# Rework of the first feed-forward start-up, the shared reciprocal-root refinement, and the final norm and output write

A Trainium2 kernel in Tile, reviewed for correctness before it was run.

## The reference

~~~python
import jax, jax.numpy as jnp
from jax import lax
import numpy as np
D_MODEL = 1024
BATCH = 1
SEQ = 1024
DEPTH = 1
MIX_WIDTH = D_MODEL
POOL_WIDTH = MIX_WIDTH // 2
POOL_WINDOWS = (2, 4, 8, 16)
N_POOL_GROUPS = len(POOL_WINDOWS)
POOL_GROUP_DIM = POOL_WIDTH // N_POOL_GROUPS
RET_WIDTH = MIX_WIDTH - POOL_WIDTH
RET_HEADS = 4
RET_HEAD_DIM = RET_WIDTH // RET_HEADS
RET_CHUNK = 128
ROPE_BASE = 10000.0
IN_WIDTH = POOL_WIDTH + 4 * RET_WIDTH
D_FF = 2816
EPS = 1e-6
kernel_name = "macaron_pool_retention_hybrid"
def rmsnorm(x, gain):
    xf = x.astype(jnp.float32)
    y = xf * lax.rsqrt(jnp.mean(xf * xf, axis=-1, keepdims=True) + EPS)
    return (y * gain.astype(jnp.float32)).astype(x.dtype)
def swiglu(x, w1, w3, w2):
    return (jax.nn.silu(x @ w1) * (x @ w3)) @ w2
def pool_mixer(u, pool_w, pool_scale):
    B, S, _ = u.shape
    ug = u.reshape(B, S, N_POOL_GROUPS, POOL_GROUP_DIM)
    t = jnp.arange(1, S + 1, dtype=jnp.float32)
    outs = []
    for gi, w in enumerate(POOL_WINDOWS):
        xg = ug[:, :, gi, :]
        cs = lax.cumsum(xg.astype(jnp.float32), axis=1)
        csp = jnp.pad(cs, ((0, 0), (w, 0), (0, 0)))
        window_sum = csp[:, w:, :] - csp[:, :S, :]
        count = jnp.minimum(t, float(w))[None, :, None]
        pooled = (window_sum / count).astype(u.dtype) - xg
        outs.append(pooled @ pool_w[gi])
    return jnp.concatenate(outs, axis=-1) * pool_scale
def rope_tables(S, D):
    inv_freq = 1.0 / (ROPE_BASE ** (jnp.arange(0, D, 2, dtype=jnp.float32) / D))
    ang = jnp.arange(S, dtype=jnp.float32)[:, None] * inv_freq[None, :]
    return jnp.cos(ang), jnp.sin(ang)
def apply_rope(t, cos, sin):
    t1, t2 = jnp.split(t, 2, axis=-1)
    c = cos[None, :, None, :]
    s = sin[None, :, None, :]
    return jnp.concatenate([t1 * c - t2 * s, t1 * s + t2 * c], axis=-1)
def retention(q, k, v, g, gain):
    B, S, _ = q.shape
    H, D, C = RET_HEADS, RET_HEAD_DIM, RET_CHUNK
    NC = S // C
    dt = q.dtype
    def heads(t):
        return t.astype(jnp.float32).reshape(B, S, H, D)
    cos, sin = rope_tables(S, D)
    qh = apply_rope(heads(q), cos, sin)
    kh = apply_rope(heads(k), cos, sin) * (D ** -0.5)
    vh = heads(v)
    def chunks(t):
        return t.reshape(B, NC, C, H, D).transpose(0, 3, 1, 2, 4)
    qc, kc, vc = chunks(qh), chunks(kh), chunks(vh)
    log_gamma = jnp.log1p(-jnp.exp2(-5.0 - jnp.arange(H, dtype=jnp.float32)))
    pos = jnp.arange(C, dtype=jnp.float32)
    rel = pos[:, None] - pos[None, :]
    intra_decay = jnp.where(rel[None] >= 0,
                            jnp.exp(log_gamma[:, None, None] * jnp.maximum(rel, 0.0)[None]),
                            0.0)
    scores = jnp.einsum('bhncd,bhnsd->bhncs', qc, kc) * intra_decay[None, :, None]
    o_intra = jnp.einsum('bhncs,bhnse->bhnce', scores, vc)
    k_tail = jnp.exp(log_gamma[:, None] * (C - 1 - pos)[None, :])
    kv = jnp.einsum('bhnsd,bhnse->nbhde', kc * k_tail[None, :, None, :, None], vc)
    chunk_decay = jnp.exp(log_gamma * C)[None, :, None, None]
    def step(R, kv_n):
        return chunk_decay * R + kv_n, R
    _, R_prev = lax.scan(step, jnp.zeros((B, H, D, D), jnp.float32), kv)
    q_head = jnp.exp(log_gamma[:, None] * (pos + 1.0)[None, :])
    o_cross = jnp.einsum('bhncd,nbhde->bhnce', qc * q_head[None, :, None, :, None], R_prev)
    o = (o_intra + o_cross).transpose(0, 2, 3, 1, 4).reshape(B, S, H, D)
    o = o * lax.rsqrt(jnp.mean(o * o, axis=-1, keepdims=True) + EPS)
    o = o.reshape(B, S, H * D) * gain.astype(jnp.float32)
    return (jax.nn.silu(g.astype(jnp.float32)) * o).astype(dt)
def setup_inputs(seed: int = 0) -> dict:
    key = jax.random.key(seed)
    ks = jax.random.split(key, 20)
    f32 = jnp.float32
    def nrm(k, shape, fan_in):
        return jax.random.normal(k, shape, f32) * (fan_in ** -0.5)
    def gain(k, shape):
        return 1.0 + 0.05 * jax.random.normal(k, shape, f32)
    L = DEPTH
    return {
        "x": jax.random.normal(ks[0], (BATCH, SEQ, D_MODEL), f32),
        "ffn1_norm": gain(ks[1], (L, D_MODEL)),
        "ffn1_w1": nrm(ks[2], (L, D_MODEL, D_FF), D_MODEL),
        "ffn1_w3": nrm(ks[3], (L, D_MODEL, D_FF), D_MODEL),
        "ffn1_w2": nrm(ks[4], (L, D_FF, D_MODEL), D_FF),
        "mix_norm": gain(ks[5], (L, D_MODEL)),
        "w_in": nrm(ks[6], (L, D_MODEL, IN_WIDTH), D_MODEL),
        "pool_w": nrm(ks[7], (L, N_POOL_GROUPS, POOL_GROUP_DIM, POOL_GROUP_DIM), POOL_GROUP_DIM),
        "pool_scale": gain(ks[8], (L, POOL_WIDTH)),
        "ret_norm": gain(ks[9], (L, RET_WIDTH)),
        "w_out": nrm(ks[10], (L, MIX_WIDTH, D_MODEL), MIX_WIDTH),
        "ffn2_norm": gain(ks[11], (L, D_MODEL)),
        "ffn2_w1": nrm(ks[12], (L, D_MODEL, D_FF), D_MODEL),
        "ffn2_w3": nrm(ks[13], (L, D_MODEL, D_FF), D_MODEL),
        "ffn2_w2": nrm(ks[14], (L, D_FF, D_MODEL), D_FF),
        "final_norm": gain(ks[15], (D_MODEL,)),
    }
def reference(x, ffn1_norm, ffn1_w1, ffn1_w3, ffn1_w2, mix_norm, w_in, pool_w, pool_scale,
              ret_norm, w_out, ffn2_norm, ffn2_w1, ffn2_w3, ffn2_w2, final_norm):
    h = x
    for l in range(DEPTH):
        h = h + 0.5 * swiglu(rmsnorm(h, ffn1_norm[l]), ffn1_w1[l], ffn1_w3[l], ffn1_w2[l])
        u = rmsnorm(h, mix_norm[l])
        proj = u @ w_in[l]
        u_pool, q, k, v, g = jnp.split(
            proj, [POOL_WIDTH, POOL_WIDTH + RET_WIDTH, POOL_WIDTH + 2 * RET_WIDTH,
                   POOL_WIDTH + 3 * RET_WIDTH], axis=-1)
        a = pool_mixer(u_pool, pool_w[l], pool_scale[l])
        b = retention(q, k, v, g, ret_norm[l])
        h = h + jnp.concatenate([a, b], axis=-1) @ w_out[l]
        h = h + 0.5 * swiglu(rmsnorm(h, ffn2_norm[l]), ffn2_w1[l], ffn2_w3[l], ffn2_w2[l])
    return rmsnorm(h, final_norm)
_drawn_inputs = setup_inputs
def setup_inputs(seed=0):
    import zlib
    import numpy as np
    out = dict(_drawn_inputs(seed))
    spreads = {}
    factors = {'ret_norm': 3.411, 'ffn2_norm': 3.474}
    for name, (base, spread) in spreads.items():
        noise = np.random.default_rng([zlib.crc32(name.encode()), seed]).standard_normal(out[name].shape)
        drawn = base * np.exp(spread * noise) if base else spread * noise
        out[name] = __import__('jax').numpy.asarray(drawn.astype(out[name].dtype))
    for name, factor in factors.items():
        out[name] = (out[name] * factor).astype(out[name].dtype)
    return out
~~~

## The kernel before

This version passed the check below.

Parts that the change does not touch are left out, as marked.

~~~python
from collections import deque
from contextlib import ExitStack
from itertools import chain
import concourse.bass as bass
import concourse.tile as tile
from concourse import mybir
from concourse._compat import with_exitstack
F32 = mybir.dt.float32
F32R = mybir.dt.float32r
AF = mybir.ActivationFunctionType
ALU = mybir.AluOpType
PSUM = bass.MemoryType.PSUM
DRAM = bass.MemoryType.DRAM
P = 128
T = 1024
D = 1024
FF = 2816
NK = D // P
NF = FF // P
DECAY = [(1.0 - 2.0 ** (-5 - i)) ** (T // 2) for i in range(4)]
NP = NF // 2
HT = 512
EPS = 1e-6
HEADS = 4
WINDOWS = (2, 4, 8, 16)
U = 512
PAD = 16
SPARE = 32
LEAD = 4
AHEAD = 3
N_PLAIN = 3
STEPS = (
# ... lines 33 to 40 left out
TS = {"t2": 0, "t1": 1, "t4": 2, "t3": 3}
GS = {"t3": 0, "t1": 1, "t4": 2, "t2": 3}
BLOCKS = {"11": 0, "12": 1, "21": 2, "22": 3}
@with_exitstack
def block(ctx, tc, a):
    nc = tc.nc
    const = ctx.enter_context(tc.tile_pool(name="const", bufs=1))
    edge = ctx.enter_context(tc.tile_pool(name="edge", bufs=1, side="right"))
    nc.vector.memset(edge.tile([P, 248], F32, name="edge")[:, :1], 0.0)
    rp = ctx.enter_context(tc.tile_pool(name="rp", bufs=1))
    wp = ctx.enter_context(tc.tile_pool(name="wp", bufs=3))
    tp = ctx.enter_context(tc.tile_pool(name="tp", bufs=1))
    pp = ctx.enter_context(tc.tile_pool(name="pp", bufs=8, space=PSUM))
    dp = ctx.enter_context(tc.tile_pool(name="dp", bufs=1, space=DRAM))
    ones = const.tile([P, P], F32R, name="ones")
    raw = wp.tile([P, U], F32, name="raw", tag="raw")
    nc.vector.memset(raw[:, :P], 1.0)
    nc.scalar.copy(ones, raw[:, :P])
    cols = const.tile([P, 40], F32, name="cols")
    g_ffn1, g_mix, g_ffn2, g_fin = (cols[:, 8 * i:8 * i + 8] for i in range(4))
    g_ret, s_pool = cols[:, 32:36], cols[:, 36:40]
    invc = const.tile([P, 16], F32, name="invc")
    rcol = const.tile([P, NK], F32, name="rcol")
    nc.vector.memset(const.tile([P, SPARE], F32, name="spare")[:, :1], 0.0)
    def ps(n=HT):
        t = pp.tile([P, HT], F32, name="ps", tag="ps")
        return t[:, :n]
    def split(src, hi, lo):
        nc.scalar.copy(hi, src)
        nc.vector.tensor_tensor(out=lo, in0=src, in1=hi.bitcast(F32), op=ALU.subtract)
    def sub(out, x, y):
        nc.vector.tensor_tensor(out=out, in0=x, in1=y, op=ALU.subtract)
    early = {}
    def fetch(*key, into=None):
        if key not in early:
            raw = wp.tile([P, U], F32, name="raw", tag="raw")
            nc.sync.dma_start(out=raw, in_=a[key[0]][key[1:]])
            early[key] = into or tuple(wp.tile([P, U], F32R, name="w" + p, tag="w" + p) for p in "hl")
            split(raw, *early[key])
    def unit(*key, then=None):
# ... lines 81 to 83 left out
        return early.pop(key)
    def mm3(out, l, r, start, stop, chained=False):
        (lh, ll), (rh, rl) = l, r
        nc.tensor.matmul(out, lh, rh, start=start, stop=False, skip_group_check=chained)
        nc.tensor.matmul(out, ll, rh, start=False, stop=False, skip_group_check=chained)
        nc.tensor.matmul(out, lh, rl, start=False, stop=stop, skip_group_check=chained)
    def cut(pair, *idx):
        return tuple(x[idx] for x in pair)
    def blk(pair, i):
        return cut(pair, slice(None), slice(i * P, i * P + P))
    def halves(n=2):
        return [slice(i * T // n, (i + 1) * T // n) for i in range(n)]
    HV = halves()
    temps = [None]
    def short(tag, w, dt=F32):
        return temps[0](tag, dt)[:, :w]
    def rstd(r, n, eps=EPS):
        w = r.shape[-1]
        hi, lo = short("n0", w, F32R), short("n1", w, F32R)
        split(r, hi, lo)
        yield
        o = ps(w)
        nc.tensor.matmul(o, ones, hi, start=True, stop=False)
        nc.tensor.matmul(o, ones, lo, start=False, stop=True)
        yield from root(o, r, n, eps)
    def root(o, r, n, eps=EPS):
        w = r.shape[-1]
        v = short("n2", w)
        if eps is EPS:
            nc.vector.tensor_scalar(out=v, in0=o, scalar1=1.0 / n, scalar2=EPS, op0=ALU.mult, op1=ALU.add)
        else:
            nc.vector.scalar_tensor_tensor(out=v, in0=o, scalar=1.0 / n, in1=eps, op0=ALU.mult, op1=ALU.add)
        yield
        nc.scalar.activation(r, v, AF.Abs_reciprocal_sqrt)
        yield
        s = short("rs", w)
        nc.vector.tensor_tensor(out=s, in0=r, in1=r, op=ALU.mult)
        nc.vector.tensor_tensor(out=s, in0=s, in1=v, op=ALU.mult)
        nc.vector.tensor_scalar(out=s, in0=s, scalar1=-0.5, scalar2=1.5, op0=ALU.mult, op1=ALU.add)
        nc.vector.tensor_tensor(out=r, in0=r, in1=s, op=ALU.mult)
    class Norm:
        def __init__(self, sq):
            self.r = rp.tile([P, T], F32, name="r", tag="r")
            self.sq, self.n = sq, 0
        def add(self, x, sl, first, eng=None):
            w = sl.stop - sl.start
            if first:
                nc.scalar.activation(self.r[:, sl], x, AF.Square)
                return
            self.n += 1
            sq = self.sq(self.n)[:, :w]
            nc.scalar.activation(sq, x, AF.Square)
            (eng or nc.vector).tensor_tensor(out=self.r[:, sl], in0=self.r[:, sl], in1=sq, op=ALU.add)
        def finish(self, sl):
            for _ in rstd(self.r[:, sl], D):
                pass
        def last(self, x, sl, n):
            first = not hasattr(self, "o")
            if first:
                self.o = ps(sl.stop - sl.start)
                nc.tensor.matmul(self.o, ones.bitcast(F32), self.r[:, sl], start=True, stop=False)
            self.n += 1
            sq = self.sq(self.n)[:, :sl.stop - sl.start]
            nc.scalar.activation(sq, x, AF.Square)
            if not first:
                nc.tensor.matmul(self.o, ones.bitcast(F32), self.prev, start=False, stop=False)
            self.prev = sq
            if n == 0:
                nc.tensor.matmul(self.o, ones.bitcast(F32), sq, start=False, stop=True)
                for _ in root(self.o, self.r[:, sl], D):
                    pass
    def scale_split(x, gain, hi, lo):
        nc.scalar.activation(hi, x, AF.Copy, scale=gain)
        nc.vector.scalar_tensor_tensor(
            out=lo, in0=x, scalar=gain, in1=hi.bitcast(F32), op0=ALU.mult, op1=ALU.subtract
        )
    class Weights:
        def __init__(self, sets, into):
            self.into, self.pools = into, None
            self.units, self.tiles = [], []
            for n, (src, names) in enumerate(sets):
                at = len(self.units)
                if names is SEVEN:
                    src, i = src
                    for b, need in (("21", 0), ("11", 0), ("12", 1), ("22", 0)):
                        self.tiles.append(((n, b), at + need, a[src][i, BLOCKS[b]]))
                    self.units += [(n, name, False) for name in SEVEN]
                else:
                    for k, (i, b) in enumerate(names):
                        self.tiles.append(((n, i, b), at + k, a[src][i, BLOCKS[b]]))
                        self.units.append((n, (i, b), n == len(sets) - 1))
            self.last_at = at
            self.raw, self.ready, self.at, self.loaded = {}, {}, 0, 0
            self.n_raw = self.n_slot = 0
        def load(self, upto):
            while self.loaded < len(self.tiles) and self.tiles[self.loaded][1] <= upto:
                key, _, part = self.tiles[self.loaded]
                pool = wp if self.pools is None or self.n_raw % 5 < 3 else self.pools
                self.n_raw += self.pools is not None
                t = self.raw[key] = pool.tile([P, U], F32, name="raw", tag="raw")
                nc.sync.dma_start(out=t, in_=part)
                self.loaded += 1
        def slot(self, kept):
            if kept and self.into and self.at - self.last_at >= 4:
                return self.into(self.at - self.last_at - 4)
            pool = wp if self.pools is None or self.n_slot % 5 < 3 else self.pools
            self.n_slot += 1
            return tuple(pool.tile([P, U], F32R, name="w" + p, tag="w" + p) for p in "hl")
        def make(self):
            n, name, kept = self.units[self.at]
            self.load(self.at + AHEAD)
            key = (n, *name) if isinstance(name, tuple) else (n, name)
            split(self.raw[(n, "s2") if name == "s4" else key], *(pair := self.slot(kept)))
            self.ready[self.at] = pair
            if name in ("11", "12", "s2", "s1"):
                out, x, y = {"11": ("s1", "21", "22"), "12": ("s2", "s1", "11"), "s2": ("s3", "11", "21"),
                             "s1": ("s2", "s2", "12")}[name]
                if name != "s1":
                    self.raw[n, out] = self.pools.tile([P, U], F32, name="S", tag="S")
                nc.vector.tensor_tensor(out=self.raw[n, out], in0=self.raw[n, x], in1=self.raw[n, y], op=ALU.add)
            self.at += 1
        def upto(self, i):
            while self.at <= min(i, len(self.units) - 1):
                self.make()
    PLAIN4 = ("11", "21", "12", "22")
    INNER4 = ("11", "12", "21", "22")
    SEVEN = tuple(s[0] for s in STEPS)
    class Ffn:
        def __init__(self, name, fl, gain, last, into=None):
            self.fl, self.gain = fl, gain
            seq = [("up", i) for i in range(3)]
            for i in range(NP - 2):
# ... lines 216 to 224 left out
            self.w = Weights(sets, into)
            self.p, self.tt, self.todo, self.held, self.i = {}, {}, deque(), [], 0
        def ctile(self):
            return self.fl.tile([P, 3, HT], F32, name="c", tag="c")
        def otile(self, name="o", dt=F32):
            return self.fl.tile([P, 2, HT], dt, name=name, tag="o", bufs=6)
        def plain(self):
            for c in ("11", "21", "22"):
                self.p[c] = self.fl.tile([P, 2, 4, HT], F32R, name="p" + c, tag="p" + c)
            self.p["12"] = self.fl.tile([P, 2, 4, HT], F32R, name="p12", tag="gt")
        def part(self, c, j):
            if c in TS:
                return self.tt[j][:, 0, TS[c]], self.tt[j][:, 1, TS[c]]
            return self.p[c][:, 0, j], self.p[c][:, 1, j]
        def temps(self):
            f = {}
            def get(tag, dt):
                which = int(tag in ("n0", "n1"))
                if which not in f:
                    f[which] = self.otile("n", (F32, F32R)[which])
                return f[which][:, int(tag in ("n1", "rs"))]
            return get
        def signed(self, out, x, y):
            nc.vector.scalar_tensor_tensor(out=out, in0=x, scalar=-1.0, in1=y, op0=ALU.mult, op1=ALU.subtract)
        def scaled(self, j, load):
            x = self.xs[j] = []
            for dh in range(2):
                d = j + 4 * dh
                t = self.otile("xs")
                nc.scalar.activation(t, load(t, d), AF.Copy, scale=self.gain[:, d:d + 1])
                x.append(t)
        xs = {}
        def sums(self, j):
# ... lines 258 to 263 left out
            g = self.tt[j] = tp.tile([P, 2, 4, HT], F32R, name=f"t{j}", tag=f"t{j}")
            for i, t in enumerate(x):
                split(t, g[:, 0, 2 * i:2 * i + 2], g[:, 1, 2 * i:2 * i + 2])
        def next(self, lead=LEAD):
            self.w.upto(self.i)
            pair = self.w.ready.pop(self.i)
            self.i += 1
            return pair
        def after(self, lead=LEAD, n=1):
            self.w.upto(self.i - 1 + lead)
            for _ in range(n + (len(self.todo) > 3)):
                if self.todo:
                    self.todo.popleft()()
        def up_plain(self, fb, r, feed=None, hooks={}):
            acc = {}
            for s, b in enumerate((PLAIN4, INNER4, PLAIN4)[fb]):
                wu = self.next()
                w, kk = int(b[0]) - 1, int(b[1]) - 1
                if w not in acc:
                    acc[w] = [ps() for _ in HV]
                for k in range(4):
                    kb = 4 * kk + k
                    if feed:
                        feed(4 * s + k)
                    for h in range(2):
                        mm3(acc[w][h], blk(wu, k), self.part(f"{kk + 1}{h + 1}", k), kb == 0, kb == NK - 1)
                    if feed and s == 0 and k < 3:
                        self.w.upto(k + 1)
                if s in hooks:
                    hooks[s]()
                if not feed or s:
                    self.after(LEAD - (s < 2 if feed else 0))
            c, gq, at = self.ctile(), self.gq_of(fb), 2 * (fb % 2)
            def scaled(w):
                for h, sl in enumerate(HV):
                    nc.vector.tensor_tensor(out=gq[:, at + h] if w else c[:, h], in0=acc[w][h], in1=r[:, sl], op=ALU.mult)
            def mult():
                x = gq[:, at:at + 2]
                nc.vector.scalar_tensor_tensor(out=x, in0=x, scalar=-1.0, in1=c[:, 0:2], op0=ALU.mult, op1=ALU.mult)
            steps = [lambda: scaled(0), lambda: self.silu(c), lambda: scaled(1), mult]
            if self.normed:
                for step in steps:
                    step()
            self.gated(fb)
            if not self.normed:
                self.held = steps + self.held
        def silu(self, c):
            nc.scalar.activation(c[:, 0:2], c[:, 0:2], AF.Silu)
        def gq_of(self, fb):
            if fb % 2 == 0:
                self.gq = self.fl.tile([P, 4, HT], F32, name="gq", tag="gq")
            return self.gq
        def gated(self, fb):
            gq = self.gq
            n = fb // 2
            if n >= NP - 2:
                def room():
                    tag = ("gt", "p11")[n - NP + 2]
                    self.gl[n] = self.fl.tile([P, 2, 4, HT], F32R, name="gl", tag=tag)
                def two(at):
                    g = self.gl[n]
                    split(gq[:, at:at + 2], g[:, 0, at:at + 2], g[:, 1, at:at + 2])
                if fb % 2 == 0:
                    self.held = [lambda: (room(), two(0))]
                else:
                    self.todo.append(lambda: two(2))
                return
            def first():
                self.gt = self.fl.tile([P, 2, 4, HT], F32R, name="gt", tag="gt")
                self.gp = self.gpool.tile([P, 2, 3, HT], F32R, name="gp", tag="gp")
                split(gq[:, 0], self.gp[:, 0, 0], self.gp[:, 1, 0])
            def t1():
                sub(gq[:, 1], gq[:, 0], gq[:, 1])
                split(gq[:, 1], self.gt[:, 0, 1], self.gt[:, 1, 1])
            def second():
                split(gq[:, 2:4], self.gp[:, 0, 1:3], self.gp[:, 1, 1:3])
            def ts():
                self.signed(gq[:, 3], gq[:, 1], gq[:, 3])
                self.signed(gq[:, 0], gq[:, 3], gq[:, 0])
                self.signed(gq[:, 2], gq[:, 3], gq[:, 2])
            def whole():
                for i in (slice(2, 4), slice(0, 1)):
                    split(gq[:, i], self.gt[:, 0, i], self.gt[:, 1, i])
            if fb % 2 == 0:
                self.held = [first, t1]
            else:
                self.todo += [second, ts, whole]
        gl = {}
        normed = False
        def release(self):
            self.todo += self.held
            self.held = []
        def up(self, fb, r):
            banks, c, gq, at = {}, self.ctile(), self.gq_of(fb), 2 * (fb % 2)
            for name, part, b, opens in STEPS:
                wu = self.next()
# ... lines 360 to 385 left out
        def down(self):
# ... lines 387 to 391 left out
            for name, part, b, opens in STEPS:
# ... lines 393 to 403 left out
                for j in range(4):
# ... lines 405 to 409 left out
                    if final and j % 2:
                        to = hq[int(q[0]) - 1, int(q[1]) - 1, j - 1:j + 1].rearrange("j p t -> p j t")
                        nc.gpsimd.dma_start(out=to, in_=out[q][j // 2], accum_op=ALU.add)
                self.after()
        def last(self, runs, fill, done):
            y = [self.fl.tile([P, 4, 2, HT], F32, name="y", tag=t) for t in ("p21", "p22")]
            for hs in ([slice(0, 2)] if len(runs) == 1 else [slice(0, 1), slice(1, 2)]):
                for d in range(0, NK, 4 // (2 * (hs.stop - hs.start))):
                    n = 4 // (2 * (hs.stop - hs.start))
                    for h in range(hs.start, hs.stop):
                        nc.sync.dma_start(
                            out=y[d // 4][:, d % 4:d % 4 + n, h], in_=hq[d // 4, h, d % 4:d % 4 + n].rearrange("j p t -> p j t")
                        )
            self.y = y
            y = [y[d // 4][:, d % 4].rearrange("p h t -> p (h t)") for d in range(NK)]
            while self.todo:
                self.todo.popleft()()
            acc, kept = {}, {}
            def share(ri, d, n):
                if (n, d // 2) not in kept:
                    kept[n, d // 2] = self.next()
                    self.w.upto(self.i + LEAD - 2)
                wu = kept[n, d // 2]
                if (ri, d) not in acc:
                    acc[ri, d] = [ps(sl.stop - sl.start) for sl in runs[ri]]
                g = self.gl[NP - 2 + n]
                for o, sl in zip(acc[ri, d], runs[ri]):
                    h, at = sl.start // HT, slice(sl.start % HT, sl.start % HT + sl.stop - sl.start)
                    for f in range(2):
                        mm3(o, blk(wu, 2 * (d % 2) + f), (g[:, 0, 2 * f + h, at], g[:, 1, 2 * f + h, at]), n == f == 0, n == f == 1)
            def finish(ri, d):
                share(ri, d, 1)
                for o, sl in zip(acc.pop((ri, d)), runs[ri]):
                    nc.vector.scalar_tensor_tensor(
                        out=y[d][:, sl], in0=o, scalar=-0.5, in1=y[d][:, sl], op0=ALU.mult, op1=ALU.add
                    )
                done(y, d, ri)
            items = [(ri, d) for ri in range(len(runs)) for d in range(NK)]
            for it in items[:fill]:
                share(*it, 0)
# ... lines 450 to 454 left out
    def fl_pool(name):
        return tc.tile_pool(name=name, bufs=1, reuse_waits="tile")
    def wb_pool(name):
        return tc.tile_pool(name=name, bufs=2, reuse_waits="tile", side="right")
    class Extra:
        def __init__(self, pool):
            self.pool = pool
        def tile(self, shape, dt, name, tag):
            return self.pool.tile(shape, dt, name=name, tag=tag, bufs={"raw": 2, "S": 3}.get(tag, 2))
    hq = dp.tile([2, 2, 4, P, HT], F32, name="h_dram", tag="h_dram")
    flp = fl_pool("f1")
    fl = flp.__enter__()
    wbp = wb_pool("wb1")
    f1 = Ffn("f1", fl, g_ffn1, [(s, i) for s in range(4) for i in (NP - 2, NP - 1)])
    f1.w.pools = Extra(wbp.__enter__())
    gpp = fl_pool("gp1")
    f1.gpool = gpp.__enter__()
    nc.scalar.dma_start(out=cols, in_=a["cols"])
    nc.scalar.dma_start(out=invc, in_=a["invc"])
    f1.plain()
    temps[0] = f1.temps()
    n1 = Norm(None)
    sq1 = [f1.gpool.tile([P, 3, T], F32, name="sq", tag="gp"), fl.tile([P, 2, T], F32, name="sq", tag="gq")]
    sq1 = [sq1[i // 3][:, i % 3] for i in range(5)]
    two = [n1.r, f1.otile("r1").rearrange("p h t -> p (h t)")]
    xin = [tp.tile([P, 4, 2, HT], F32, name="x", tag=t) for t in ("t3", "t2")]
    xin = [xin[k // 4][:, k % 4] for k in range(NK)]
    def x_load(k):
        nc.sync.dma_start(out=xin[k], in_=a["x"][k // 4, :, k % 4].rearrange("h p t -> p h t"))
    nc.sync.dma_start(out=xin[0][:, 0], in_=a["x"][0, 0, 0])
    def feed1(step):
        if step == 0:
            return
        if step >= NK:
            square(step - NK)
            return
        for n in {1: (3,), 2: (4, 5), 3: (6, 7)}.get(step, ()):
            x_load(n)
        x_split(step)
    def square(k):
        x = xin[k].rearrange("p h t -> p (h t)")
        if k < 2:
            nc.scalar.activation(two[k], x, AF.Square)
        else:
            sq = sq1[k - 2] if k < 7 else f1.otile("sq").rearrange("p h t -> p (h t)")
            nc.scalar.activation(sq, x, AF.Square)
            nc.gpsimd.dma_start(out=two[k % 2], in_=sq, accum_op=ALU.add)
    def x_split(k):
        for h in range(2):
            scale_split(xin[k][:, h], g_ffn1[:, k:k + 1], *f1.part(f"{k // 4 + 1}{h + 1}", k % 4))
    def first_ups(f, r, feed, hooks):
        for fb in range(N_PLAIN):
            if f.normed:
                f.release()
            f.up_plain(fb, r, None if fb else feed, {s: h for s in range(4) if (h := hooks.get((fb, s)))})
    def finish_both(n, f):
        if n is n1:
            nc.vector.tensor_tensor(out=two[0], in0=two[0], in1=two[1], op=ALU.add)
        for sl in HV:
            temps[0] = f.temps()
            n.finish(sl)
        f.normed = True
        f.release()
    f1.w.upto(0)
    nc.sync.dma_start(out=xin[0][:, 1], in_=a["x"][0, 1, 0])
    x_load(1)
    x_load(2)
    x_split(0)
    def early_hooks(n, f, load, first=False):
        hooks = {(1, 1) if first else (0, 1): lambda: finish_both(n, f)}
        for j, at in enumerate(((0, 3), (1, 0), (1, 2), (1, 3)) if first else ((0, 2), (0, 3), (1, 0), (1, 1))):
            def hook(j=j):
                if first:
                    for d in range(3 * j, min(3 * j + 3, NK)):
                        tc.keep_in_program_order(nc.sync.dma_start(
                            out=hq[d // 4, :, d % 4].rearrange("h p t -> p h t"), in_=xin[d]
                        ))
                if j < 3:
                    f.scaled(j, load)
                if j == 2:
                    f.scaled(3, load)
                f.sums(j)
            hooks[at] = hook
        return hooks
    first_ups(f1, n1.r, feed1, early_hooks(n1, f1, lambda t, d: xin[d], True))
    def body(f, r):
        for kind, i in f.seq[N_PLAIN:]:
# ... lines 542 to 544 left out
            else:
                f.down()
    body(f1, n1.r)
    um, nm = [], [None]
    def done1(y, d, ri):
        if not um:
            for m in range(4):
                t = tp.tile([P, 2, 2, T], F32R, name=f"um{m}", tag=f"t{m}")
                um.extend((t[:, i, 0], t[:, i, 1]) for i in range(2))
            sq = fl.tile([P, 2, T], F32, name="sq", tag="gq")
            nm[0] = Norm(lambda n: sq[:, n % 2])
        nc.gpsimd.dma_start(out=hq[d // 4, :, d % 4].rearrange("h p t -> p h t"), in_=y[d].rearrange("p (h t) -> p h t", h=2))
        scale_split(y[d], g_mix[:, d:d + 1], um[d][0], um[d][1])
        nm[0].add(y[d], slice(0, T), d == 0)
        if d == 6:
            fetch("w_t", 3, 0)
    f1.release()
    f1.last([HV], 2, done1)
    gpp.__exit__(None, None, None)
    flp.__exit__(None, None, None)
    wbp.__exit__(None, None, None)
    u, r = um, nm[0].r
    cr = tc.tile_pool(name="cr", bufs=1, reuse_waits="tile", side="right")
    cpool = cr.__enter__()
    ma = tc.tile_pool(name="ma", bufs=1, reuse_waits="tile")
    pool = ma.__enter__()
    temps[0] = lambda tag, dt: pool.tile([P, HT], dt, name=tag, tag="t1" if tag == "rs" else tag, bufs=2 if tag == "rs" else 1)
    cat = [None] * 8
    cosr = pool.tile([P, T], F32, name="cosr")
    sinr = pool.tile([P, T], F32, name="sinr")
    gam = pool.tile([P, HEADS, NK], F32, name="gam")
    vscale = pool.tile([P, HEADS, NK], F32, name="vscale")
    mask = pool.tile([P, P], F32, name="mask")
    eye = pool.tile([P, P], F32R, name="eye")
    nc.scalar.dma_start(out=gam, in_=a["gam"])
    nc.scalar.dma_start(out=mask, in_=a["mask"][0])
    raw_eye = pool.tile([P, P], F32, name="raw_eye")
    nc.scalar.dma_start(out=raw_eye, in_=a["mask"][1])
    nc.scalar.copy(eye, raw_eye)
    r_dram = dp.tile([1, T], F32, name="r_dram", tag="r_dram")
    blks = [("w_t", b, kk) for b in (3, 2, 1, 0, 4, 8, 12, 5, 9, 13, 6, 10, 14, 7, 11, 15) for kk in range(2)]
    follow = dict(zip(blks, blks[1:] + [("w_o", 0, 1)]))
    follow["w_t", 12, 1] = ("w_v", 0, 0)
    follow["w_t", 14, 1] = ("w_v", 1, 0)
    def proj(blk, evac, late=None):
        acc = [ps() for _ in HV]
        for kk in range(2):
            wu = unit("w_t", blk, kk, then=follow["w_t", blk, kk])
            for k in range(4):
                kb = 4 * kk + k
                st = cut(wu, slice(None), slice(k * P, k * P + P))
                for h, sl in enumerate(HV):
# ... lines 597 to 609 left out
    def proj_v(pair):
        vh = pool.tile([P, NK, 256], F32R, name="vh", tag="vh")
        vl = pool.tile([P, NK, 256], F32R, name="vl", tag="vl")
# ... lines 613 to 628 left out
    def rope(name):
        n = 2 if name == "q" else 1
        w, bufs = (HT, 3) if name == "q" else (T, 2)
        out = [
            tuple(pool.tile([P, w], F32R, name=name + p, tag=name + p, bufs=bufs) for p in "hl") for _ in range(n)
        ]
        todo = []
        def evac(sl, o):
            e = pool.tile([P, HT], F32, name="e", tag="e", bufs=2)
            f = pool.tile([P, HT], F32, name="f", tag="t1", bufs=2)
# ... lines 639 to 648 left out
    def gate():
        sg = pool.tile([P, T], F32, name="sg", tag="sg", bufs=2)
# ... lines 651 to 655 left out
    def scores(hd, h, j):
# ... lines 657 to 661 left out
        e = pool.tile([P, P], F32, name="p", tag="pe", bufs=2)
        ph = pool.tile([P, HT], F32R, name="ph", tag="ph", bufs=2)[:, :n]
        pl = pool.tile([P, HT], F32R, name="pl", tag="pl", bufs=2)[:, :n]
# ... lines 665 to 669 left out
    def turn(hd, i):
        if i == 0:
            keyt[hd] = pool.tile([P, 2, 4, P], F32R, name="kt", tag="dec")
# ... lines 673 to 676 left out
    def summed(hd):
# ... lines 678 to 681 left out
        t = pool.tile([P, 2, P], F32R, name="st", tag="st", bufs=2)
# ... lines 683 to 692 left out
    def close(hd, h):
        if h == 0:
            if hd == HEADS - 1:
                cat[4 + hd] = cat_tile(7)
            else:
                cat[4 + hd] = tuple(cpool.tile([P, T], F32R, name=f"c{p}{hd}") for p in "hl")
        sl, o = HV[h], acc.pop((hd, h))
        y, ro = (pool.tile([P, HT], F32, name=n, tag=n, bufs=b) for n, b in (("y", 1), ("ro", 2)))
        if h == 0:
            epst[hd] = pool.tile([P, HT], F32, name="ep", tag="ep", bufs=2)
# ... lines 703 to 711 left out
    def cat_tile(i):
        m = i // 2
        if m not in cats:
            cats[m] = tp.tile([P, 2, 2, T], F32R, name=f"cat{m}", tag=f"t{m}")
        return cats[m][:, i % 2, 0], cats[m][:, i % 2, 1]
    pool_dram = dp.tile([4, 2, P, T], F32R, name="pool_dram", tag="pool_dram")
    wpu = unit("pool_w")
    def pool_in(gi):
        w = WINDOWS[gi]
        t = pool.tile([P, T + 64], F32, name="pu", tag="vh")
        nc.vector.memset(t[:, 0:PAD], 0.0)
        out = []
        def evac(sl, o):
# ... lines 725 to 728 left out
            for lv in range(gi + 1):
                nxt = pool.tile([P, T + 64], F32, name="pw", tag=("vl", "dec")[lv % 2])
# ... lines 731 to 741 left out
            hi, lo = tuple(pool.tile([P, T], F32R, name="e" + p, tag="k" + p, bufs=2) for p in "hl")
# ... lines 743 to 745 left out
    def pool_out(gi, e):
        for h, sl in enumerate(HV):
            o = ps()
            mm3(o, cut(wpu, slice(None), slice(gi * P, gi * P + P)), cut(e, slice(None), sl), True, True)
            s = pool.tile([P, HT], F32, name="po", tag="t0", bufs=2)
            nc.scalar.activation(s, o, AF.Copy, scale=s_pool[:, gi:gi + 1])
            pair = [pool.tile([P, HT], F32R, name="o" + p, tag="p" + p, bufs=2) for p in "hl"]
# ... lines 753 to 865 left out
    ma.__exit__(None, None, None)
    flp = fl_pool("f2")
    fl = flp.__enter__()
    keep = {}
    def into(n):
        if "t" not in keep:
            keep["t"] = tp.tile([P, 4, 2, U], F32R, name="wk", tag="t1")
        return keep["t"][:, n, 0], keep["t"][:, n, 1]
    order = [(s, NP - 2 + n) for s, n in ((0, 0), (1, 0), (0, 1), (1, 1), (2, 0), (2, 1), (3, 0), (3, 1))]
    f2 = Ffn("f2", fl, g_ffn2, order, into)
    f2.plain()
    sq2 = fl.tile([P, 2, T], F32, name="sq", tag="gq")
    n2 = Norm(lambda n: sq2[:, n % 2])
    hin = {}
    def h_again(x, d):
        nc.gpsimd.dma_start(out=x, in_=hq[d // 4, :, d % 4].rearrange("h p t -> p h t"))
        return x
    for d in range(6):
        hin[d] = f2.otile("h")
        h_again(hin[d], d)
    for d, kbs in calls[6:]:
        run(w_out(d, kbs))
        if kbs[-1] != NK - 1:
            continue
        if not plan and f2.w.loaded == 0 and f2.w.at == 0:
            f2.w.load(1)
        if d in (1, 2):
            hin[5 + d] = f2.otile("h")
            h_again(hin[5 + d], 5 + d)
        for h, sl in enumerate(HV):
            x = hin[d][:, h]
            nc.vector.tensor_tensor(out=x, in0=wo[d][h], in1=x, op=ALU.add)
            scale_split(x, g_ffn2[:, d:d + 1], *f2.part(f"{d // 4 + 1}{h + 1}", d % 4))
        nc.gpsimd.dma_start(out=hq[d // 4, :, d % 4].rearrange("h p t -> p h t"), in_=hin[d])
        n2.add(hin[d].rearrange("p h t -> p (h t)"), slice(0, T), d == 0)
    cr.__exit__(None, None, None)
    wbp = wb_pool("wb2")
    f2.w.pools = Extra(wbp.__enter__())
    gpp = fl_pool("gp2")
    f2.gpool = gpp.__enter__()
    f2.w.upto(2)
    first_ups(f2, n2.r, None, early_hooks(n2, f2, h_again))
    body(f2, n2.r)
    nf = [None]
    def done2(y, d, ri):
        sl = RUNS[ri][0]
        if nf[0] is None:
            sq = fl.tile([P, 4, HT], F32, name="sq", tag="gq")
            nf[0] = Norm(lambda n: sq[:, n % 4])
        if sl.stop == T and d > NK - 3:
            temps[0] = f2.temps()
            nf[0].last(y[d][:, sl], sl, NK - 1 - d)
        else:
            nf[0].add(y[d][:, sl], sl, d == 0)
        for _ in range(1 + ri // 2):
            if gives:
                gives.popleft()()
        if ri and d == 3:
            temps[0] = f2.temps()
            nf[0].finish(RUNS[ri - 1][0])
            gives.extend(lambda k=k, sl=RUNS[ri - 1][0]: give(y, k, sl) for k in range(NK))
        elif ri == len(RUNS) - 1 and d > NK - 3:
            for k in range(NK - 2) if d == NK - 2 else (d - 1, d):
                nc.scalar.activation(y[k][:, sl], y[k][:, sl], AF.Copy, scale=g_fin[:, k:k + 1])
            if d == NK - 1:
                while gives:
                    gives.popleft()()
                n, h = sl.stop - sl.start, slice(sl.start % HT, sl.stop % HT or HT)
                for m in range(4):
                    x = f2.y[m // 2][:, m % 2 * 2:m % 2 * 2 + 2, sl.start // HT, h]
                    nc.vector.tensor_tensor(
                        out=x, in0=x, in1=nf[0].r[:, sl].unsqueeze(1).to_broadcast([P, 2, n]), op=ALU.mult
                    )
                    (nc.sync, nc.scalar)[m % 2].dma_start(
                        out=a["out"][2 * m:2 * m + 2, :, sl].rearrange("k p t -> p k t"), in_=x
                    )
    gives = deque()
    def give(y, k, sl):
        nc.vector.scalar_tensor_tensor(
            out=y[k][:, sl], in0=y[k][:, sl], scalar=g_fin[:, k:k + 1], in1=nf[0].r[:, sl], op0=ALU.mult, op1=ALU.mult
        )
        nc.sync.dma_start(out=a["out"][k, :, sl], in_=y[k][:, sl])
    RUNS = [[HV[0]], [slice(512, 768)], [slice(768, 1024)]]
    f2.release()
    f2.last(RUNS, 4, done2)
    wbp.__exit__(None, None, None)
    gpp.__exit__(None, None, None)
    flp.__exit__(None, None, None)
def _tables(np):
# ... lines 955 to 965 left out
    eps = np.tile((EPS * np.exp(2 * lg[:, None] * left[:HT])).astype(f)[:, None], (1, P, 1))
    mask = np.stack([np.triu(np.ones((P, P), f)), np.eye(P, dtype=f)])
    invc = np.tile((1.0 / np.arange(1, 17)).astype(f)[None], (P, 1))
    return cos2, sin2, gam, eps, mask, invc
def _arrange(np, i):
# ... lines 971 to 985 left out
    wv = v.reshape(4, 2, P, 2, 256).transpose(3, 0, 2, 1, 4).reshape(2, 4, P, U)
    colv = lambda z: z.reshape(-1, P).T
    cols = np.concatenate(
        [colv(i[n]) for n in ("ffn1_norm", "mix_norm", "ffn2_norm", "final_norm", "ret_norm", "pool_scale")], 1
# ... lines 990 to 1011 left out
def kernel(**inputs):
# ... lines 1013 to 1017 left out
    args = {
        n: nc.dram_tensor(f"in_{n}", v.shape, mybir.dt.from_np(v.dtype), kind="ExternalInput").ap()
        for n, v in arrays.items()
    }
    args["out"] = nc.dram_tensor("out_y", (NK, P, T), F32, kind="ExternalOutput").ap()
# ... lines 1023 to 1028 left out
~~~

## The change

The change aims to shorten the head and tail of the kernel. A dedicated `up_first` walks the contraction once with four open PSUM accumulators, so each part of x is used for both halves of the weight block as soon as it arrives; weight loads are staged by an adjustable `ahead`, and two dummy matmuls warm the tensor engine. The sum of squares for the first norm moves from accumulating DMAs to ScalarE and VectorE, and the norm finishes later, with the first block's accumulators copied out unscaled. The Newton step of the root becomes one Square and two fused operations, and the output is pre-scaled by the final gain and written in four two-row pieces per run.

~~~diff
--- before.py
+++ after.py
@@ -116,12 +116,11 @@
         yield
         nc.scalar.activation(r, v, AF.Abs_reciprocal_sqrt)
         yield
         s = short("rs", w)
-        nc.vector.tensor_tensor(out=s, in0=r, in1=r, op=ALU.mult)
-        nc.vector.tensor_tensor(out=s, in0=s, in1=v, op=ALU.mult)
-        nc.vector.tensor_scalar(out=s, in0=s, scalar1=-0.5, scalar2=1.5, op0=ALU.mult, op1=ALU.add)
-        nc.vector.tensor_tensor(out=r, in0=r, in1=s, op=ALU.mult)
+        nc.scalar.activation(s, r, AF.Square)
+        nc.vector.scalar_tensor_tensor(out=s, in0=s, scalar=-0.5, in1=v, op0=ALU.mult, op1=ALU.mult)
+        nc.vector.scalar_tensor_tensor(out=r, in0=s, scalar=1.5, in1=r, op0=ALU.add, op1=ALU.mult)
     class Norm:
         def __init__(self, sq):
             self.r = rp.tile([P, T], F32, name="r", tag="r")
             self.sq, self.n = sq, 0
@@ -137,19 +136,17 @@
         def finish(self, sl):
             for _ in rstd(self.r[:, sl], D):
                 pass
         def last(self, x, sl, n):
-            first = not hasattr(self, "o")
-            if first:
-                self.o = ps(sl.stop - sl.start)
-                nc.tensor.matmul(self.o, ones.bitcast(F32), self.r[:, sl], start=True, stop=False)
             self.n += 1
             sq = self.sq(self.n)[:, :sl.stop - sl.start]
             nc.scalar.activation(sq, x, AF.Square)
-            if not first:
+            if n:
+                self.prev = sq
+            else:
+                self.o = ps(sl.stop - sl.start)
+                nc.tensor.matmul(self.o, ones.bitcast(F32), self.r[:, sl], start=True, stop=False)
                 nc.tensor.matmul(self.o, ones.bitcast(F32), self.prev, start=False, stop=False)
-            self.prev = sq
-            if n == 0:
                 nc.tensor.matmul(self.o, ones.bitcast(F32), sq, start=False, stop=True)
                 for _ in root(self.o, self.r[:, sl], D):
                     pass
     def scale_split(x, gain, hi, lo):
@@ -174,8 +171,9 @@
                         self.units.append((n, (i, b), n == len(sets) - 1))
             self.last_at = at
             self.raw, self.ready, self.at, self.loaded = {}, {}, 0, 0
             self.n_raw = self.n_slot = 0
+            self.ahead = AHEAD
         def load(self, upto):
             while self.loaded < len(self.tiles) and self.tiles[self.loaded][1] <= upto:
                 key, _, part = self.tiles[self.loaded]
                 pool = wp if self.pools is None or self.n_raw % 5 < 3 else self.pools
@@ -190,9 +188,9 @@
             self.n_slot += 1
             return tuple(pool.tile([P, U], F32R, name="w" + p, tag="w" + p) for p in "hl")
         def make(self):
             n, name, kept = self.units[self.at]
-            self.load(self.at + AHEAD)
+            self.load(self.at + self.ahead)
             key = (n, *name) if isinstance(name, tuple) else (n, name)
             split(self.raw[(n, "s2") if name == "s4" else key], *(pair := self.slot(kept)))
             self.ready[self.at] = pair
             if name in ("11", "12", "s2", "s1"):
@@ -273,27 +271,47 @@
             self.w.upto(self.i - 1 + lead)
             for _ in range(n + (len(self.todo) > 3)):
                 if self.todo:
                     self.todo.popleft()()
-        def up_plain(self, fb, r, feed=None, hooks={}):
+        def up_first(self, r, feed, hooks):
+            acc = [[ps() for _ in HV] for _ in range(2)]
+            for kk in range(2):
+                wu = [self.next(), self.next()]
+                for k in range(4):
+                    kb = 4 * kk + k
+                    feed(kb)
+                    for h in range(2):
+                        for w in range(2):
+                            mm3(acc[w][h], blk(wu[w], k), self.part(f"{kk + 1}{h + 1}", k), kb == 0, kb == NK - 1)
+                    if kb in hooks:
+                        hooks[kb]()
+                    if k % 2:
+                        self.after(2 + kk + k // 2)
+            c, gq = self.ctile(), self.gq_of(0)
+            for h in range(2):
+                nc.scalar.copy(c[:, h], acc[0][h])
+                nc.scalar.copy(gq[:, h], acc[1][h])
+            def scaled(x):
+                nc.vector.tensor_tensor(out=x, in0=x, in1=r.rearrange("p (h t) -> p h t", h=2), op=ALU.mult)
+            def mult():
+                x = gq[:, 0:2]
+                nc.vector.scalar_tensor_tensor(out=x, in0=x, scalar=-1.0, in1=c[:, 0:2], op0=ALU.mult, op1=ALU.mult)
+            self.gated(0)
+            self.held = [lambda: scaled(c[:, 0:2]), lambda: self.silu(c), lambda: scaled(gq[:, 0:2]), mult] + self.held
+        def up_plain(self, fb, r, hooks={}):
             acc = {}
             for s, b in enumerate((PLAIN4, INNER4, PLAIN4)[fb]):
                 wu = self.next()
                 w, kk = int(b[0]) - 1, int(b[1]) - 1
                 if w not in acc:
                     acc[w] = [ps() for _ in HV]
                 for k in range(4):
                     kb = 4 * kk + k
-                    if feed:
-                        feed(4 * s + k)
                     for h in range(2):
                         mm3(acc[w][h], blk(wu, k), self.part(f"{kk + 1}{h + 1}", k), kb == 0, kb == NK - 1)
-                    if feed and s == 0 and k < 3:
-                        self.w.upto(k + 1)
                 if s in hooks:
                     hooks[s]()
-                if not feed or s:
-                    self.after(LEAD - (s < 2 if feed else 0))
+                self.after(LEAD)
             c, gq, at = self.ctile(), self.gq_of(fb), 2 * (fb % 2)
             def scaled(w):
                 for h, sl in enumerate(HV):
                     nc.vector.tensor_tensor(out=gq[:, at + h] if w else c[:, h], in0=acc[w][h], in1=r[:, sl], op=ALU.mult)
@@ -470,66 +488,87 @@
     gpp = fl_pool("gp1")
     f1.gpool = gpp.__enter__()
     nc.scalar.dma_start(out=cols, in_=a["cols"])
     nc.scalar.dma_start(out=invc, in_=a["invc"])
+    warm = f1.otile("warm")[:, 0]
+    nc.vector.memset(warm, 1.0)
+    o = ps()
+    for i in range(2):
+        nc.tensor.matmul(o, warm[:, :P], warm, start=i == 0, stop=i == 1)
     f1.plain()
     temps[0] = f1.temps()
     n1 = Norm(None)
-    sq1 = [f1.gpool.tile([P, 3, T], F32, name="sq", tag="gp"), fl.tile([P, 2, T], F32, name="sq", tag="gq")]
-    sq1 = [sq1[i // 3][:, i % 3] for i in range(5)]
-    two = [n1.r, f1.otile("r1").rearrange("p h t -> p (h t)")]
+    sq1 = f1.gpool.tile([P, 3, T], F32, name="sq", tag="gp")
     xin = [tp.tile([P, 4, 2, HT], F32, name="x", tag=t) for t in ("t3", "t2")]
     xin = [xin[k // 4][:, k % 4] for k in range(NK)]
     def x_load(k):
         nc.sync.dma_start(out=xin[k], in_=a["x"][k // 4, :, k % 4].rearrange("h p t -> p h t"))
-    nc.sync.dma_start(out=xin[0][:, 0], in_=a["x"][0, 0, 0])
+    def x_half(k, h):
+        nc.sync.dma_start(out=xin[k][:, h], in_=a["x"][k // 4, h, k % 4])
+    x_half(0, 0)
+    PACE = {0: ((), (1,), ()), 1: ((4, 5), (2,), ()), 2: ((6,), (3,), ()), 3: ((7,), (4,), (0,)), 4: ((), (5,), (1,)),
+            5: ((), (6,), (2,)), 6: ((), (7,), (3,)), 7: ((), (), (4, 5))}
     def feed1(step):
-        if step == 0:
-            return
-        if step >= NK:
-            square(step - NK)
-            return
-        for n in {1: (3,), 2: (4, 5), 3: (6, 7)}.get(step, ()):
-            x_load(n)
-        x_split(step)
+        load, parts, squares = PACE[step]
+        for k in load:
+            x_load(k)
+        for k in parts:
+            x_split(k)
+        for k in squares:
+            square(k)
     def square(k):
         x = xin[k].rearrange("p h t -> p (h t)")
-        if k < 2:
-            nc.scalar.activation(two[k], x, AF.Square)
+        if k == 0:
+            nc.scalar.activation(n1.r, x, AF.Square)
         else:
-            sq = sq1[k - 2] if k < 7 else f1.otile("sq").rearrange("p h t -> p (h t)")
+            sq = sq1[:, k % 3]
             nc.scalar.activation(sq, x, AF.Square)
-            nc.gpsimd.dma_start(out=two[k % 2], in_=sq, accum_op=ALU.add)
-    def x_split(k):
-        for h in range(2):
+            nc.vector.tensor_tensor(out=n1.r, in0=n1.r, in1=sq, op=ALU.add)
+    def x_split(k, hs=(0, 1)):
+        for h in hs:
             scale_split(xin[k][:, h], g_ffn1[:, k:k + 1], *f1.part(f"{k // 4 + 1}{h + 1}", k % 4))
     def first_ups(f, r, feed, hooks):
         for fb in range(N_PLAIN):
             if f.normed:
                 f.release()
-            f.up_plain(fb, r, None if fb else feed, {s: h for s in range(4) if (h := hooks.get((fb, s)))})
+            here = {s: h for s in range(NK) if (h := hooks.get((fb, s)))}
+            if feed and fb == 0:
+                f.up_first(r, feed, here)
+            else:
+                f.up_plain(fb, r, here)
     def finish_both(n, f):
-        if n is n1:
-            nc.vector.tensor_tensor(out=two[0], in0=two[0], in1=two[1], op=ALU.add)
         for sl in HV:
             temps[0] = f.temps()
             n.finish(sl)
         f.normed = True
         f.release()
+    f1.w.ahead = 1
     f1.w.upto(0)
-    nc.sync.dma_start(out=xin[0][:, 1], in_=a["x"][0, 1, 0])
-    x_load(1)
+    x_half(0, 1)
+    x_half(1, 0)
+    x_half(1, 1)
+    f1.w.ahead = 0
+    x_split(0, (0,))
+    f1.w.upto(1)
     x_load(2)
-    x_split(0)
+    x_split(0, (1,))
+    f1.w.load(2)
+    x_load(3)
+    f1.w.load(3)
+    f1.w.ahead = AHEAD
     def early_hooks(n, f, load, first=False):
-        hooks = {(1, 1) if first else (0, 1): lambda: finish_both(n, f)}
-        for j, at in enumerate(((0, 3), (1, 0), (1, 2), (1, 3)) if first else ((0, 2), (0, 3), (1, 0), (1, 1))):
+        hooks = {} if first else {(0, 1): lambda: finish_both(n, f)}
+        for j, at in enumerate(((0, 7), (1, 0), (1, 2), (1, 3)) if first else ((0, 2), (0, 3), (1, 0), (1, 1))):
             def hook(j=j):
                 if first:
+                    for k in {0: (6, 7)}.get(j, ()):
+                        square(k)
                     for d in range(3 * j, min(3 * j + 3, NK)):
                         tc.keep_in_program_order(nc.sync.dma_start(
                             out=hq[d // 4, :, d % 4].rearrange("h p t -> p h t"), in_=xin[d]
                         ))
+                if first and j == 2:
+                    finish_both(n, f)
                 if j < 3:
                     f.scaled(j, load)
                 if j == 2:
                     f.scaled(3, load)
@@ -911,41 +950,38 @@
         sl = RUNS[ri][0]
         if nf[0] is None:
             sq = fl.tile([P, 4, HT], F32, name="sq", tag="gq")
             nf[0] = Norm(lambda n: sq[:, n % 4])
-        if sl.stop == T and d > NK - 3:
+        final = sl.stop == T
+        for _ in range(({}, {5: 1, 7: 1}, {1: 1, 3: 1, 7: 2})[ri].get(d, 0)):
+            if gives:
+                gives.popleft()()
+        if final and d > NK - 3:
             temps[0] = f2.temps()
             nf[0].last(y[d][:, sl], sl, NK - 1 - d)
         else:
             nf[0].add(y[d][:, sl], sl, d == 0)
-        for _ in range(1 + ri // 2):
-            if gives:
+        if final and d == NK - 2:
+            for _ in range(2):
                 gives.popleft()()
+        if d > 0:
+            for k in (d - 1, d) if d == NK - 1 else (d - 1,):
+                nc.scalar.activation(y[k][:, sl], y[k][:, sl], AF.Copy, scale=g_fin[:, k:k + 1])
         if ri and d == 3:
             temps[0] = f2.temps()
             nf[0].finish(RUNS[ri - 1][0])
-            gives.extend(lambda k=k, sl=RUNS[ri - 1][0]: give(y, k, sl) for k in range(NK))
-        elif ri == len(RUNS) - 1 and d > NK - 3:
-            for k in range(NK - 2) if d == NK - 2 else (d - 1, d):
-                nc.scalar.activation(y[k][:, sl], y[k][:, sl], AF.Copy, scale=g_fin[:, k:k + 1])
-            if d == NK - 1:
-                while gives:
-                    gives.popleft()()
-                n, h = sl.stop - sl.start, slice(sl.start % HT, sl.stop % HT or HT)
-                for m in range(4):
-                    x = f2.y[m // 2][:, m % 2 * 2:m % 2 * 2 + 2, sl.start // HT, h]
-                    nc.vector.tensor_tensor(
-                        out=x, in0=x, in1=nf[0].r[:, sl].unsqueeze(1).to_broadcast([P, 2, n]), op=ALU.mult
-                    )
-                    (nc.sync, nc.scalar)[m % 2].dma_start(
-                        out=a["out"][2 * m:2 * m + 2, :, sl].rearrange("k p t -> p k t"), in_=x
-                    )
+            gives.extend(lambda m=m, sl=RUNS[ri - 1][0]: give(m, sl, nc.sync) for m in range(4))
+        elif final and d == NK - 1:
+            for m in range(4):
+                give(m, sl, (nc.sync, nc.scalar)[m % 2])
     gives = deque()
-    def give(y, k, sl):
-        nc.vector.scalar_tensor_tensor(
-            out=y[k][:, sl], in0=y[k][:, sl], scalar=g_fin[:, k:k + 1], in1=nf[0].r[:, sl], op0=ALU.mult, op1=ALU.mult
+    def give(m, sl, queue):
+        n, h = sl.stop - sl.start, slice(sl.start % HT, sl.stop % HT or HT)
+        x = f2.y[m // 2][:, m % 2 * 2:m % 2 * 2 + 2, sl.start // HT, h]
+        nc.vector.tensor_tensor(
+            out=x, in0=x, in1=nf[0].r[:, sl].unsqueeze(1).to_broadcast([P, 2, n]), op=ALU.mult
         )
-        nc.sync.dma_start(out=a["out"][k, :, sl], in_=y[k][:, sl])
+        queue.dma_start(out=a["out"][2 * m:2 * m + 2, :, sl].rearrange("k p t -> p k t"), in_=x)
     RUNS = [[HV[0]], [slice(512, 768)], [slice(768, 1024)]]
     f2.release()
     f2.last(RUNS, 4, done2)
     wbp.__exit__(None, None, None)
~~~

## The check

The check is the build for the chip, then a run in the instruction-level simulator with its race detector on. The run must end, and the outputs must be finite and agree with the reference within bounds. The ways it can end:

A. it passes
B. a data race: two accesses to the same memory (SBUF, PSUM or DRAM) that nothing orders, a PSUM bank conflict among them
C. a semaphore race: a wait that different increments can meet, or an increment or clear that is not ordered with a wait and can change what the wait sees
D. deadlock or hang: instructions wait on each other for ever, whether the build finds the cycle, the simulator stops, or the run times out
E. NaN or inf turns up in an output or on the way
F. wrong values: finite, but they differ from the reference by more than the check allows
G. a read of memory that was never written or still holds another tile's data, or an access out of bounds
H. the build refuses the kernel: no space, an operand or instruction that the hardware rules do not allow, or a check of the builder such as low-precision accumulation
I. the chip stops the program with an error

## The review, before the run

**Weight order.** `up_first` takes `[self.next(), self.next()]` per `kk`. That consumes blocks 11, 21, 12, 22, which is `PLAIN4`. The part `f"{kk + 1}{h + 1}"` matches where `x_split` writes.

**Weight slots.** There are five pair slots, three in `wp` and two in the extra pool.
- The preamble makes units 0 and 1 and loads 0 to 3.
- `self.after(2 + kk + k // 2)` makes up to unit 3, then 4, then 6, then 7.
- Units 5 and 6 take the slots of units 0 and 1, whose matmuls are already emitted. Unit 7 follows the last matmul of unit 2.
- Raw tile u takes the slot of u-5, already split. No load waits on later code.

**x pipeline.** Loads 0 to 3 come in the preamble, 4 and 5 at step 1, 6 at step 2, 7 at step 3. Splits run one step before their matmul. `PACE` squares 0 to 5 and hook 0 squares 6 and 7, so all eight enter `n1.r` once, and k=0 is the initial write. `sq1[:, k % 3]` is reused only under tracked dependencies.

**Deferred work of block 0.** This was the most doubtful place, since `c`, `gq` and `gt` have one slot each.
- `finish_both` runs at fb=1, s=2 and releases six closures.
- `after` pops two there (six queued) and two at s=3 (four queued). `mult`, the last reader of the old `c`, therefore precedes the `ctile()` of fb=1.
- The queue is then `first, t1, second, ts, whole`. In fb=2 it drains 2+1+1+1, so `whole` is emitted before the new `gq` is written.
- `t1` writes `gt`, which shares a slot with `p12`. It is emitted after s=0, and `p12` is last read at s=1. The old version had the same placement, and those matmuls do not depend on `gt`, so no cycle arises.
- `first` takes the `gp` slot from `sq1` after all squares.

**Norm before use.** The block 0 scalings are queued only inside `finish_both`. Those of fb=1 run inline afterwards, because `normed` is set at s=2.

**PSUM.** One warm bank and four accumulators are live in `up_first`, each group in its own bank with start at kb=0 and stop at kb=7. ScalarE copies free them. fb=1 needs four more plus the norm's. Eight buffers suffice.

**Tags `o`, `t2`, `t3`.** `warm` frees after its two matmuls. Four norm temporaries and four `xs` tiles exceed six slots together, but the norm does not depend on `xs`, so later tiles simply wait. `sums(2)` reuses `t2` after the squares, stores and `scaled(3)` that read x have been emitted.

**Root.** `(s * -0.5) * v`, then `(s + 1.5) * r`, is the same Newton step. Generator yields are unchanged.

**`Norm.last`.** d=6 only keeps `prev`. d=7 sums r (d=0..5), `prev` and `sq`. The square buffer rotates over four, so `prev` survives.

**Output.** y[d-1] is gain-scaled at step d, after its square at d-1. At d=7 both 6 and 7 are scaled, after the square of y[7].
- Run 0's four gives go at (1,5), (1,7), (2,1), (2,3).
- Run 1's four go two at d=6 and two at d=7. The unguarded `popleft` at d=6 finds four entries.
- Run 2 is given directly.
- The slice `h` is 0:512, 0:256 and 256:512 for the three runs, and `m` maps to rows 2m and 2m+1.

**Space and rules.** No tag grows: `sq1` equals `gp` in size and `warm` replaces `r1`. The fp32 warm matmul has 512 columns, one bank, which the Trainium skill's PSUM page allows. New VectorE operands all start at partition 0.

**Least trust.** The slot ordering around `gt`/`p12` and the drain of `todo` deserve the least trust, because parts of `sums` and `body` are not shown. The visible counts close it.

Chances: A 0.91, B 0.01, C 0.01, D 0.03, E 0.005, F 0.015, G 0.01, H 0.01, I 0.00.

Forecast: A

## The result

The version passed the check. It also gave the right result on a Trainium2 chip.

## Which parts matter

Each of these was run through the same check:

- the change without its part at lines 915 to 947 (from `if sl.stop == T and d > NK - 3:`) of the kernel before: passed the check

## Why

The version passed the check, and the chip gave the right result. The run that left out the edits to lines 915 to 947 also passed. So the other edits pass the check with the old output code too. Every slip below is not run.

**Output pieces.** This place has the least slack, because the old drain `while gives:` is gone.
- Four closures for the first run enter `gives` at (ri, d) = (1, 3). The table `({}, {5: 1, 7: 1}, {1: 1, 3: 1, 7: 2})` takes them at (1, 5), (1, 7), (2, 1) and (2, 3).
- At (2, 3) the table takes its entry before `gives.extend`, so exactly four entries for the second run remain. Two leave at d = 6 and two at d = 7.
- The third run is given directly. Eight go in and eight come out. One entry too few in the table would leave two output rows of a run unwritten.

**Final gain.** The scaling of `y[d - 1]` stands after the norm has squared that row in the previous step. At d = 7 rows 6 and 7 are both scaled, after `add`, or `last` in the final run, has squared row 7. Scaling a row ahead of its own square would put the gain into the mean, and the values would be wrong.

**Deferred work of block 0.**
- `finish_both` runs in the hook at (1, 2) and releases six closures. `after` takes two at s = 2 and two at s = 3, so `mult` is emitted before block 1 calls `ctile()`.
- The queue is then `first, t1, second, ts, whole`. It empties as 2, 1, 1, 1 over block 2, before the next `gq` tile is made.
- Had `mult` been left behind the new `c` tile, block 1's first write to that single slot would have preceded the old tile's last read in code order. That could end in a deadlock.

**`gt` in the slot of `p12`.**
- `t1`, the first writer of `gt`, is emitted after s = 0 of block 2. It must wait for the `p12` matmuls of s = 1, which come later in the code.
- Those matmuls use weight unit 9. After unit 8, `self.w.upto(self.i - 1 + lead)` reaches unit 12 before any closure is taken.
- The split of unit 9 therefore stands before `t1` on ScalarE, and nothing that s = 1 needs stands behind it.

**Weights in `up_first`.** The four units are 11, 21, 12 and 22, taken two per `kk`. The calls of `after` make units up to 3, 4, 6 and 7. Units 5 and 6 reuse the slots of 0 and 1 after their matmuls, and unit 7 reuses that of 2 after its last matmul.

**First norm.** Squares 0 to 5 come from `PACE`, and 6 and 7 from the hook at (0, 7). Each row of x enters `n1.r` once, before `finish_both`. The copies into `c` and `gq` free the four accumulators, so block 0 needs no norm to release its banks.

**Root.** `(s * -0.5) * v` and then `(s + 1.5) * r` is the former Newton step. The yields are unchanged.

The evidence does not separate `up_first`, the root and the norm from one another. Part of the body of `sums` and the end of `Ffn.last` are left out above, so what they do there rests on the pass alone.

## On a chip

The version gave the right result on a Trainium2 chip, so the question of values that a simulator pass leaves open is answered for the run reported. Whether the warm-up matmuls and the new schedule save time is shown by nothing here. The page "PSUM — Partial Sum Buffer" of the Trainium skill says written bits persist on the chip between kernels; the accumulation groups visible in the code open with `start` set on their first matmul, so they do not inherit those bits.

## The review in hindsight

The forecast was right. The deciding step was the count of closures: "`after` pops two there (six queued) and two at s=3 (four queued)", followed by the drain of five over block 2. It showed that the single slots of `c` and `gq` are handed over in code order. The count of gives, four and four, was the other step that mattered.

One argument stopped short, the one on the output. On `gt` and `p12` the review rightly noted that the old version had the same placement, and wrote that "those matmuls do not depend on `gt`, so no cycle arises". By the line `self.w.upto(self.i - 1 + lead)`, unit 12 is reached before `t1` is taken, and s = 1 needs unit 9.

On the output the review listed where the pieces go, and said that the unguarded `popleft` finds four entries. It did not say that the final drain had been removed, so that a surplus entry would never be issued. The same numbers cover that case as well.

## What to carry to other kernels

When a change replaces a drain loop by a fixed table of pops, add up all pushes and all pops over every trip, with the order of push and pop inside one trip. When deferred work writes a tile whose slot is still read by later code, check the direct operands of those later reads and also what those operands depend on. When an in-place scale moves ahead of a norm's use, place each scale after the square of the same row.
